# A change to a kernel

A Trainium2 kernel in Tile. Each change is traced through the code before it is run; then its result is given, and at the end why.

## The inputs

From the reference program:

~~~python
D_MODEL = 2048
BATCH = 1
SEQ = 256
DEPTH = 1
LRU_WIDTH = 2560
LRU_HEADS = 20
LRU_HEAD_DIM = LRU_WIDTH // LRU_HEADS
LRU_CONV = 4
LRU_CONV_LEFT = 2
LRU_C = 8.0
CONV_WIDTH = 2048
CONV_GROUPS = 16
SHORT_CONV = 3
SHORT_CONV_LEFT = 1
D_FF = 4 * D_MODEL
ALPHA = float((2 * DEPTH) ** 0.25)
BETA = float((8 * DEPTH) ** -0.25)
LN_EPS = 1e-5
SPLIT_SIZES = (LRU_WIDTH, CONV_WIDTH, CONV_WIDTH, CONV_WIDTH, D_MODEL, D_MODEL)
SPLIT_POINTS = tuple(int(v) for v in np.cumsum(SPLIT_SIZES)[:-1])
IN_COLS = int(sum(SPLIT_SIZES))
_first_inputs = first_inputs
_narrow_inputs = first_inputs
HEAD_DIM = 64
A_HEADS = 8
A_WIDTH = A_HEADS * HEAD_DIM
DILATED_PAIRS = ((128, 1), (512, 4), (2048, 16))
B_WIDTH = 512
CONV_WIDTH_2 = 31
C_Q_HEADS = 16
C_KV_HEADS = 2
C_WIDTH = C_Q_HEADS * HEAD_DIM
C_WINDOW = 128
MIX_WIDTH = A_WIDTH + B_WIDTH + C_WIDTH
IN_WIDTH = sum(IN_WIDTHS)
D_FF_2 = -(-(8 * D_MODEL) // (3 * 256)) * 256
BLOCK = 128
EPS = 1e-6
def setup_inputs(seed=0):
    out = dict(first_inputs(seed))
    for name, value in second_inputs(seed + 1).items():
        if name != "x":
            out[name + "_2"] = value
    return out
def setup_inputs(seed=0):
    import zlib
    import numpy as np
    out = dict(_drawn_inputs(seed))
    spreads = {}
    factors = {'mlp_b2': 8.0,
     'norm1_g_2': 8.0,
     'w_in_2': 8.0,
     'a_q_g_2': 8.0,
     'a_k_g_2': 8.0,
     'conv_w_2': 8.0,
     'conv_b_2': 200.0,
     'conv_ln_g_2': 200.0,
     'conv_ln_b_2': 200.0,
     'c_q_g_2': 8.0,
     'c_k_g_2': 8.0,
     'c_sinks_2': 21.434,
     'w_out_2': 8.0,
     'norm2_g_2': 8.0,
     'w_gate_2': 8.0,
     'w_up_2': 8.0,
     'w_down_2': 8.0}
    for name, (base, spread) in spreads.items():
        noise = np.random.default_rng([zlib.crc32(name.encode()), seed]).standard_normal(out[name].shape)
        drawn = base * np.exp(spread * noise) if base else spread * noise
        out[name] = __import__('jax').numpy.asarray(drawn.astype(out[name].dtype))
    for name, factor in factors.items():
        out[name] = (out[name] * factor).astype(out[name].dtype)
    return out
~~~

## The kernel

This version passes the check below. Parts that the changes do not touch are left out, as marked.

~~~python
# ... lines 1 to 3 stand in the diff
from concourse import mybir
from concourse._compat import with_exitstack
F32 = mybir.dt.float32
F32R = mybir.dt.float32r
AF = mybir.ActivationFunctionType
OP = mybir.AluOpType
AX = mybir.AxisListType
PSUM = bass.MemoryType.PSUM
S = 256
D = 2048
# ... lines 14 to 16 left out
ALPHA = float(2.0 ** 0.25)
LN_EPS = 1e-5
EPS = 1e-6
NEG = -1.0e30
_PV = [
# ... lines 22 to 25 left out
    ("aqg", 1), ("akg", 1), ("cqg", 1), ("ckg", 1), ("sink", 16),
# ... lines 27 to 33 left out
@with_exitstack
def two_blocks(ctx: ExitStack, tc, a, out):
    nc = tc.nc
    V, A, T = nc.vector, nc.scalar, nc.tensor
# ... lines 38 to 44 stand in the diff
    ident = consts.tile([128, 128], F32, name="ident")
    def pc(name, i=0):
        o = _OFF[name] + i
        return pv[:, o:o + 1]
    def pr(name):
        o = _OFF[name]
        return pv[:, o:o + dict(_PV)[name]]
    def evt(name="ev"):
        return ep.tile([128, 2, 512], F32, name=name, tag="ev")
    def trt(name="tr"):
# ... lines 55 to 87 stand in the diff
    def transpose_pair(ev, p):
        tp = trt("tp")
        v = tp.rearrange("p (h s) -> p h s", h=2)
        for h in range(2):
            for t in range(2):
                f = (2 * p + h) * 128
                T.transpose(v[:, h, t * 128:(t + 1) * 128], ev[:, t, f:f + 128], ident)
        return v
    def rsqrt(dst, src, mul, eps):
        V.tensor_scalar(dst, src, mul, eps, op0=OP.mult, op1=OP.add)
        A.activation(dst, dst, AF.Sqrt)
# ... lines 99 to 123 stand in the diff
    hpool = hp.enter_context(tc.tile_pool(name="H", bufs=1, side="right"))
    lp = ExitStack()
    lt = lp.enter_context(tc.tile_pool(name="lru", bufs=1))
    sp = lt.tile([128, 40], F32, name="sp")
    n8 = lt.tile([128, 40], F32, name="n8")
    p8 = lt.tile([128, 40], F32, name="p8")
    lam = pr("lam")
    z = lt.tile([128, 40], F32, name="spz")
    s1 = lt.tile([128, 40], F32, name="sps")
    s2 = lt.tile([128, 40], F32, name="sps2")
    V.tensor_scalar(z, lam, -1.0, None, op0=OP.mult)
    V.tensor_tensor(z, lam, z, OP.min)
    A.activation(z, z, AF.Exp)
    V.tensor_scalar(s1, z, 2.0, None, op0=OP.add)
    V.reciprocal(s1, s1)
# ... lines 139 to 141 left out
    V.tensor_scalar(sp, s2, 2.0 / (2 * NT + 1), 2.0 / (2 * NT - 1), op0=OP.mult, op1=OP.add)
    for n in range(NT - 2, -1, -1):
        V.tensor_mul(sp, sp, s2)
        V.tensor_scalar(sp, sp, 2.0 / (2 * n + 1), None, op0=OP.add)
    V.tensor_mul(sp, sp, s1)
    V.tensor_scalar(z, lam, -1.0, 0.0, op0=OP.mult, op1=OP.max)
    V.tensor_add(sp, sp, z)
# ... lines 149 to 232 stand in the diff
                V.scalar_tensor_tensor(v[:, h, 1:], tp[:, h, :S - 1], pc("scw", 3 * kt),
                                       v[:, h, 1:], OP.mult, OP.add)
                V.scalar_tensor_tensor(v[:, h, :S - 1], tp[:, h, 1:], pc("scw", 3 * kt + 2),
                                       v[:, h, :S - 1], OP.mult, OP.add)
            tb = transpose_pair(evb, p)
# ... lines 238 to 253 stand in the diff
        sg = evt("sg")
        A.activation(sg, ac1, AF.Sigmoid)
        V.tensor_mul(sg, sg, res[:, :, cbs(cb)])
        ac2 = acct()
        gemm(ac2, a["w_gc"][cb], xt)
        sh = evt("sh")
        A.activation(sh, ac2, AF.Sigmoid)
        ac3 = acct()
        gemm(ac3, a["w_conv_out"][cb], zt)
# ... lines 263 to 315 stand in the diff
            f = ap.tile([128, 2, 16, S], F32R, name="ff", tag="A", bufs=2)
# ... lines 317 to 328 stand in the diff
                    kt = 16 * q + 4 * b + 2 * p + h
                    A.activation(r[:, h], tp[:, h], AF.Relu, bias=pc("b1", kt))
# ... lines 331 to 344 stand in the diff
    mlp1(2)
# ... lines 346 to 361 stand in the diff
    def sumsq(cb):
        for t in range(2):
            jk = trt("jk")
            A.activation(jk, res[:, t, cbs(cb)], AF.Square, accum_out=ss4[:, t, cb:cb + 1])
    def rms(dst):
# ... lines 367 to 374 stand in the diff
    cm = tp_.tile([128, 3, 384], F32, name="cm")
    nc.sync.dma_start(cm, a["masks"])
# ... lines 377 to 384 stand in the diff
    gemm(acg, a["w_in2"][4], h2)
    eg = evt("eg")
# ... lines 387 to 395 stand in the diff
        A.copy(hb, tp)
        for h in range(2):
# ... lines 398 to 411 stand in the diff
        sb = st.tile([128, 6], F32, name="sb", tag="sb")
        mv = st.tile([128, 2], F32, name="mvb", tag="mv")
        rs = st.tile([128, 1], F32, name="rsb", tag="rs")
        V.bn_stats(sb, tk)
# ... lines 416 to 422 stand in the diff
        for h in range(2):
            ct = 2 * p + h
            A.activation(g[:, h], tp[:, h], AF.Sigmoid, scale=pc("clg", ct), bias=pc("clb", ct))
            A.activation(v[:, h], tp[:, h], AF.Identity, scale=pc("clg", ct), bias=pc("clb", ct))
# ... lines 427 to 432 stand in the diff
        for t in range(2):
            sv = sq[:, :64 * n]
            A.activation(sv, x[:, t, :64 * n], AF.Square)
            V.tensor_reduce(rr[:, t], sv.rearrange("p (h d) -> p h d", d=64), AX.X, OP.add)
        rsqrt(rr, rr, 1.0 / 64, EPS)
# ... lines 438 to 457 stand in the diff
                q = qT[b:b + 64, h // 2]
# ... lines 459 to 465 stand in the diff
                sms[h] = sm
            hh = slice(2 * g, 2 * g + 2)
            if sink is None:
                V.tensor_scalar(ngm[:, hh], mx[:, hh], -0.125, None, op0=OP.mult)
            else:
                V.scalar_tensor_tensor(ngm[:, hh], mx[:, hh], 0.125, bcast(sink[:, hh], 2), OP.mult, OP.max)
                V.tensor_scalar(ngm[:, hh], ngm[:, hh], -1.0, None, op0=OP.mult)
            for h in (2 * g, 2 * g + 1):
                sm = sms[h]
                for t, sl in ((0, slice(0, 128)), (1, slice(128, 384))):
                    if cnt is None:
                        A.activation(sm[:, sl], sm[:, sl], AF.Exp, scale=0.125, bias=ngm[:, h, t:t + 1],
                                     accum_out=den[:, h, t:t + 1])
                    else:
# ... lines 480 to 575 stand in the diff
    def gu(gi):
        if gi % 2 == 0:
            f = ap.tile([128, 2, 12, S], F32R, name="fd", tag="A", bufs=2)
        else:
            f = hp2.tile([128, 2, 12, S], F32R, name="fd", tag="H")
        ffd[gi] = f
# ... lines 582 to 587 stand in the diff
                V.scalar_tensor_tensor(sg[:, t], acg[:, t], rstd2[:, t:t + 1], sg[:, t], OP.mult, OP.mult)
            acu = acct()
            gemm(acu, a["w_up"][b], x3)
# ... lines 591 to 599 stand in the diff
            acc = acct()
            gemm(acc, a["w_down"][cb, b0:b1], ffd[gi])
            V.tensor_add(res[:, :, cbs(cb)], res[:, :, cbs(cb)], acc)
            if gi == 3:
                nc.sync.dma_start(out[:, :, cbs(cb)], res[:, :, cbs(cb)])
    gu(0)
    gu(1)
    down(0)
    gu(2)
    down(1)
# ... lines 610 to 615 stand in the diff
def _fm(v):
    v = np.asarray(v).reshape(-1)
    return v.reshape(-1, 128).T
def _layout(i):
# ... lines 620 to 622 left out
    r["x"] = x.reshape(2, 128, D).transpose(1, 0, 2)
    r["xT"] = x.T.reshape(4, 4, 128, S).transpose(0, 2, 1, 3)
    w = _wtile(i["w_in"])
    o = 0
    for name, n in (("w_lru", 5), ("w_cx", 4), ("w_cb", 4), ("w_cg", 4), ("w_gl", 4), ("w_gc", 4)):
# ... lines 628 to 634 stand in the diff
    r["w_in2"] = _wtile(w2[:, :3584])
    r["w_in2kv"] = w2[:, 3584:].reshape(4, 4, 128, 256).transpose(0, 2, 1, 3)
    r["w_out2"] = _wtile(i["w_out_2"][0])
# ... lines 638 to 640 left out
    r["rows"] = np.stack([i["ln1_g"], i["ln1_b"], i["mlp_b2"], i["ln2_g"], i["ln2_b"]])
    def inter(v):
        v = v.reshape(v.shape[0], -1, 128)
        return v.transpose(2, 1, 0).reshape(128, -1)
    p = {
        "lcw": inter(i["lru_conv_w"]), "lcb": _fm(i["lru_conv_b"]),
# ... lines 647 to 667 left out
def kernel(**inputs):
# ... lines 669 to 674 left out
    for name, v in _layout(inputs).items():
        arrays[f"in_{name}_dram"] = v
        args[name] = nc.dram_tensor(f"in_{name}_dram", v.shape, _mybir.dt.from_np(v.dtype),
                                    kind="ExternalInput").ap()
# ... lines 679 to 684 left out
~~~

## The check

Each version is built for the chip and then run in the instruction-level simulator with its race detector on. The run must end, and the outputs must be finite and agree with the reference within bounds. A version can fail by a data race, a semaphore race, a deadlock, NaN or inf, wrong values, a read of memory that it has not written, or a refusal by the build. The simulator fills memory that was never written with NaN and refuses most reads of bytes that still belong to an earlier tile. Tile gives a tile its slot at its first write; tiles of one tag take their slots in the order in which the code first writes them, while other ready work may be reordered; a deadlock over slots is found when the kernel is built. The race detector takes semaphore waits and drains, with what follows from them, as order. Queue order serves between TensorE's matmuls and transposes, except in the row-tile case below; on another engine it does not order a compute instruction's write after an earlier compute instruction's read, whatever the distance. It also counts as data races, when nothing orders them, two engines on one PSUM bank and 32-partition quadrant, reads included; two matmuls from different row tiles of one tiling mode into one bank and quadrant; and two Pool instructions in which different Q7 cores both read or both write the same 16 partitions, the cores being counted from each operand's start partition. A wait on an engine's compute instruction covers its earlier compute instructions. Most reads of SBUF or PSUM bytes last written under another tensor's name are refused, padding included.

## Change 1, to the kernel above

~~~diff
--- before.py
+++ after.py
@@ -1,3 +1,4 @@
+from collections import deque
 from contextlib import ExitStack
 import numpy as np
 import concourse.bass as bass
@@ -38,7 +39,7 @@
     consts = ctx.enter_context(tc.tile_pool(name="consts", bufs=1))
     wp = ctx.enter_context(tc.tile_pool(name="wp", bufs=1))
     ap = ctx.enter_context(tc.tile_pool(name="acts", bufs=1))
-    ep = ctx.enter_context(tc.tile_pool(name="ev", bufs=3))
+    ep = ctx.enter_context(tc.tile_pool(name="ev", bufs=4))
     st = ctx.enter_context(tc.tile_pool(name="stat", bufs=4))
     ps = ctx.enter_context(tc.tile_pool(name="ps", bufs=1, space=PSUM))
     pv = consts.tile([128, NPV], F32, name="pv")
@@ -55,33 +56,75 @@
         return ps.tile([128, 512], F32, name=name, tag="tr", bufs=4)
     def acct(name="acc"):
         return ps.tile([128, 2, 512], F32, name=name, tag="acc", bufs=2)
-    def wpiece(raw, h):
-        wh = wp.tile([128, 2, 512], F32R, name="wh", tag="wh", bufs=4)
-        wl = wp.tile([128, 2, 512], F32R, name="wl", tag="wl", bufs=4)
+    main_q, slow_q = deque(), deque()
+    def later(fn=None, act=None, ks=(), q=main_q):
+        q.append((fn, act, frozenset(ks)))
+    def step(q):
+        if q:
+            fn = q.popleft()[0]
+            if fn is not None:
+                fn()
+    def pump():
+        step(main_q)
+        step(slow_q)
+    def flush():
+        while main_q or slow_q:
+            pump()
+    def need(act, ks):
+        for q in (main_q, slow_q):
+            while any(p[1] is act and p[2].intersection(ks) for p in q):
+                step(q)
+    def wsplit(raw, cols=512):
+        with tc.high_priority(offset=200):
+            wh = wp.tile([128, 2, 512], F32R, name="wh", tag="wh", bufs=4)
+            wl = wp.tile([128, 2, 512], F32R, name="wl", tag="wl", bufs=4)
+            A.activation(wh[:, :, :cols], raw, AF.Copy)
+            V.tensor_sub(wl[:, :, :cols], raw, wh[:, :, :cols].bitcast(F32))
         return wh, wl
-    def gemm(acc, src, act, order=None, cols=512):
+    BOTH = (0, 1)
+    def gemm(acc, src, act, order=None, cols=512, cut=None, mid=None, fine=False):
         n = src.shape[0]
-        order = order or range(n)
-        for ci, c in enumerate(order):
-            with tc.high_priority(offset=400):
-                raw = wp.tile([128, 4, 512], F32, name="raw", tag="raw", bufs=3)
-                nc.sync.dma_start(raw[:, :, :cols], src[c])
-            for h in range(2):
-                with tc.high_priority(offset=200):
-                    wh, wl = wpiece(raw, h)
-                    A.activation(wh[:, :, :cols], raw[:, 2 * h:2 * h + 2, :cols], AF.Copy)
-                    V.tensor_sub(wl[:, :, :cols], raw[:, 2 * h:2 * h + 2, :cols],
-                                 wh[:, :, :cols].bitcast(F32))
-                for i in range(2):
-                    k = 4 * c + 2 * h + i
-                    first = ci == 0 and h == 0 and i == 0
-                    last = ci == n - 1 and h == 1 and i == 1
-                    for t in range(2):
-                        xh = act[:, 0, k, t * 128:(t + 1) * 128]
-                        xl = act[:, 1, k, t * 128:(t + 1) * 128]
-                        T.matmul(acc[:, t, :cols], xh, wh[:, i, :cols], start=first, stop=False)
-                        T.matmul(acc[:, t, :cols], xh, wl[:, i, :cols], start=False, stop=False)
-                        T.matmul(acc[:, t, :cols], xl, wh[:, i, :cols], start=False, stop=last)
+        order = list(order or range(n))
+        np_ = 2 * n
+        plan = [(p, BOTH) for p in range(np_)]
+        if cut == "tail":
+            plan = plan[:-4] + [(p, (t,)) for t in BOTH for p in range(np_ - 4, np_)]
+        elif cut == "head":
+            plan = [(p, (t,)) for t in BOTH for p in range(4)] + plan[4:]
+        raws, pieces = {}, {}
+        for si, (p, ts) in enumerate(plan):
+            c = order[p // 2]
+            h = p % 2
+            if c not in raws:
+                with tc.high_priority(offset=400):
+                    raw = wp.tile([128, 4, 512], F32, name="raw", tag="raw", bufs=3)
+                    if fine and p == 0:
+                        nc.sync.dma_start(raw[:, :2, :cols], src[c][:, :2])
+                        nc.sync.dma_start(raw[:, 2:, :cols], src[c][:, 2:])
+                    else:
+                        nc.sync.dma_start(raw[:, :, :cols], src[c])
+                    raws[c] = raw
+            if p not in pieces:
+                pieces[p] = wsplit(raws[c][:, 2 * h:2 * h + 2, :cols], cols)
+            wh, wl = pieces[p]
+            k0 = 4 * c + 2 * h
+            need(act, [(k, t) for k in (k0, k0 + 1) for t in ts])
+            for i in range(2):
+                k = k0 + i
+                first = p == 0 and i == 0
+                last = p == np_ - 1 and i == 1
+                for t in ts:
+                    xh = act[:, 0, k, t * 128:(t + 1) * 128]
+                    xl = act[:, 1, k, t * 128:(t + 1) * 128]
+                    T.matmul(acc[:, t, :cols], xh, wh[:, i, :cols], start=first, stop=False)
+                    T.matmul(acc[:, t, :cols], xh, wl[:, i, :cols], start=False, stop=False)
+                    T.matmul(acc[:, t, :cols], xl, wh[:, i, :cols], start=False, stop=last)
+            if mid is not None and si == len(plan) - 5:
+                mid()
+            else:
+                pump()
+    def kk(k0, n=2):
+        return [(k, t) for k in range(k0, k0 + n) for t in BOTH]
     def split(hi, lo, src):
         A.activation(hi, src, AF.Copy)
         V.tensor_sub(lo, src, hi.bitcast(F32))
@@ -99,25 +142,23 @@
         V.reciprocal(dst, dst)
     def bcast(vec, n):
         return vec[:, :, None].to_broadcast([128, vec.shape[1], n])
-    def bnorm(zz, stats, eps):
-        for t in range(2):
-            mv = st.tile([128, 2], F32, name="mv", tag="mv")
-            V.bn_aggr(mv, stats[:, t])
-            rs = st.tile([128, 1], F32, name="rs", tag="rs")
-            rsqrt(rs, mv[:, 1:2], 1.0, eps)
-            for cb in range(4):
-                sl = zz[:, t, cb * 512:(cb + 1) * 512]
-                V.tensor_scalar(sl, sl, mv[:, 0:1], rs, op0=OP.subtract, op1=OP.mult)
-    def rows(name, i, cb):
+    def rows(i, cb):
         return bass.AP(tensor=a["rows"].tensor, offset=a["rows"].offset + i * D + cb * 512,
                        ap=[[0, 128], [1, 512]])
+    def row2(v):
+        return v[:, None, :].to_broadcast([128, 2, 512])
+    def cbs(cb):
+        return slice(cb * 512, (cb + 1) * 512)
     xt = ap.tile([128, 2, 16, S], F32R, name="xt", tag="A", bufs=2)
-    for c in range(4):
-        with tc.high_priority(offset=600):
+    def load_x(c):
+        with tc.high_priority(offset=500):
             raw = wp.tile([128, 4, 512], F32, name="raw", tag="raw", bufs=3)
             rv = raw[:, :, :S]
             nc.sync.dma_start(rv, a["xT"][c])
             split(xt[:, 0, 4 * c:4 * c + 4], xt[:, 1, 4 * c:4 * c + 4], rv)
+    load_x(0)
+    for c in range(1, 4):
+        later(lambda c=c: load_x(c), xt, kk(4 * c, 4))
     nc.sync.dma_start(pv, a["pv"])
     nc.sync.dma_start(ident, a["ident"])
     hp = ExitStack()
@@ -149,84 +190,76 @@
     V.tensor_scalar(n8, sp, -8.0, None, op0=OP.mult)
     V.tensor_scalar(p8, sp, 8.0, None, op0=OP.mult)
     hs = hpool.tile([128, 2, 20, S], F32R, name="hs", tag="H")
-    def lru_pair(ev, wh, wl, blk, p):
-        tp = transpose_pair(ev, p)
-        u = lt.tile([128, 2, S], F32, name="u", tag="u", bufs=2)
-        us = lt.tile([128, 2, 2, S], F32R, name="us", tag="us", bufs=1)
-        for h in range(2):
-            kt = 4 * blk + 2 * p + h
-            A.activation(u[:, h], tp[:, h], AF.Identity, scale=pc("lcw", 4 * kt + 2), bias=pc("lcb", kt))
-            for k, d in ((0, 2), (1, 1)):
-                V.scalar_tensor_tensor(u[:, h, d:], tp[:, h, :S - d], pc("lcw", 4 * kt + k),
-                                       u[:, h, d:], OP.mult, OP.add)
-            V.scalar_tensor_tensor(u[:, h, :S - 1], tp[:, h, 1:], pc("lcw", 4 * kt + 3),
-                                   u[:, h, :S - 1], OP.mult, OP.add)
-        split(us[:, 0], us[:, 1], u)
-        R = lt.tile([128, 2, 2, S], F32, name="R", tag="R", bufs=1)
-        I = lt.tile([128, 2, 2, S], F32, name="I", tag="I", bufs=1)
-        B = lt.tile([128, 2, 2, S], F32, name="B", tag="B", bufs=1)
-        for h in range(2):
-            kt = 4 * blk + 2 * p + h
-            for d in range(2):
-                gp = trt("gp")
-                for g in range(2):
-                    o = gp[:, g * S:(g + 1) * S]
-                    f = (2 * d + g) * 128
-                    T.matmul(o, wh[:, h, f:f + 128], us[:, 0, h], start=True, stop=False)
-                    T.matmul(o, wh[:, h, f:f + 128], us[:, 1, h], start=False, stop=False)
-                    T.matmul(o, wl[:, h, f:f + 128], us[:, 0, h], start=False, stop=True)
-                A.activation(R[:, h, d], gp[:, :S], AF.Sigmoid, bias=pc("ba", 2 * kt + d))
-                A.activation(I[:, h, d], gp[:, S:], AF.Sigmoid, bias=pc("bx", 2 * kt + d))
-        V.tensor_mul(I, I, u[:, :, None, :].to_broadcast([128, 2, 2, S]))
-        for h in range(2):
-            kt = 4 * blk + 2 * p + h
-            for d in range(2):
-                q = 2 * kt + d
-                A.activation(B[:, h, d], R[:, h, d], AF.Tanh, scale=p8[:, q:q + 1])
-                A.activation(R[:, h, d], R[:, h, d], AF.Exp, scale=n8[:, q:q + 1])
-        M = lt.tile([128, 2, 2, S], F32, name="M", tag="M", bufs=1)
-        V.tensor_mul(M, R, R)
-        V.scalar_tensor_tensor(B.rearrange("p h d s -> p (h d s)"), M.rearrange("p h d s -> p (h d s)"),
-                               1.0, B.rearrange("p h d s -> p (h d s)"), OP.add, OP.mult)
-        A.activation(B, B, AF.Sqrt)
-        V.tensor_mul(B, B, I)
-        for h in range(2):
-            V.tensor_tensor_scan(M[:, h, 0], R[:, h, 0], B[:, h, 0], 0.0, OP.mult, OP.add)
-            V.tensor_tensor_scan(M[:, h, 1, ::-1], R[:, h, 1, ::-1], B[:, h, 1, ::-1], 0.0,
-                                 OP.mult, OP.add)
-        V.tensor_add(u, M[:, :, 0], M[:, :, 1])
+    def lru_pair(ev, blk, p):
+        s = {}
         k0 = 4 * blk + 2 * p
-        split(hs[:, 0, k0:k0 + 2], hs[:, 1, k0:k0 + 2], u)
-    for blk in range(5):
-        acc = acct()
-        gemm(acc, a["w_lru"][blk], xt)
-        ev = evt()
-        A.copy(ev, acc)
-        with tc.high_priority(offset=200):
-            raw = wp.tile([128, 4, 512], F32, name="raw", tag="raw", bufs=3)
-            nc.sync.dma_start(raw, a["w_gates"][blk])
-        for p in range(2):
-            wh, wl = wpiece(raw, p)
-            A.activation(wh, raw[:, 2 * p:2 * p + 2], AF.Copy)
-            V.tensor_sub(wl, raw[:, 2 * p:2 * p + 2], wh.bitcast(F32))
-            lru_pair(ev, wh, wl, blk, p)
-    zt = ap.tile([128, 2, 16, S], F32R, name="zt", tag="A", bufs=2)
-    vp = lp.enter_context(tc.tile_pool(name="vt", bufs=2))
-    for j in range(4):
-        acx = acct()
-        gemm(acx, a["w_cx"][j], xt)
-        evx = evt("evx")
-        A.copy(evx, acx)
-        acg = acct()
-        gemm(acg, a["w_cg"][j], xt)
-        V.tensor_mul(evx, evx, acg)
-        acb = acct()
-        gemm(acb, a["w_cb"][j], xt)
-        evb = evt("evb")
-        A.copy(evb, acb)
-        for p in range(2):
+        def conv():
+            tp = transpose_pair(ev, p)
+            u = s["u"] = lt.tile([128, 2, S], F32, name="u", tag="u", bufs=2)
+            us = s["us"] = lt.tile([128, 2, 2, S], F32R, name="us", tag="us", bufs=2)
+            for h in range(2):
+                kt = k0 + h
+                A.activation(u[:, h], tp[:, h], AF.Identity, scale=pc("lcw", 4 * kt + 2), bias=pc("lcb", kt))
+                for k, d in ((0, 2), (1, 1)):
+                    V.scalar_tensor_tensor(u[:, h, d:], tp[:, h, :S - d], pc("lcw", 4 * kt + k),
+                                           u[:, h, d:], OP.mult, OP.add)
+                V.scalar_tensor_tensor(u[:, h, :S - 1], tp[:, h, 1:], pc("lcw", 4 * kt + 3),
+                                       u[:, h, :S - 1], OP.mult, OP.add)
+            split(us[:, 0], us[:, 1], u)
+        def gates():
+            with tc.high_priority(offset=400):
+                raw = wp.tile([128, 4, 512], F32, name="raw", tag="raw", bufs=3)
+                nc.sync.dma_start(raw[:, :2], a["w_gates"][2 * blk + p])
+            wh, wl = wsplit(raw[:, :2])
+            us = s["us"]
+            R = s["R"] = lt.tile([128, 2, 2, S], F32, name="R", tag="R", bufs=1)
+            I = s["I"] = lt.tile([128, 2, 2, S], F32, name="I", tag="I", bufs=1)
+            for h in range(2):
+                for d in range(2):
+                    q = 2 * (k0 + h) + d
+                    gp = trt("gp")
+                    for g in range(2):
+                        o = gp[:, g * S:(g + 1) * S]
+                        f = (2 * d + g) * 128
+                        T.matmul(o, wh[:, h, f:f + 128], us[:, 0, h], start=True, stop=False)
+                        T.matmul(o, wh[:, h, f:f + 128], us[:, 1, h], start=False, stop=False)
+                        T.matmul(o, wl[:, h, f:f + 128], us[:, 0, h], start=False, stop=True)
+                    A.activation(R[:, h, d], gp[:, :S], AF.Sigmoid, bias=pc("ba", q))
+                    A.activation(I[:, h, d], gp[:, S:], AF.Sigmoid, bias=pc("bx", q))
+        def decay():
+            R, I, u = s["R"], s["I"], s["u"]
+            B = s["B"] = lt.tile([128, 2, 2, S], F32, name="B", tag="B", bufs=1)
+            M = s["M"] = lt.tile([128, 2, 2, S], F32, name="M", tag="M", bufs=1)
+            V.tensor_mul(I, I, u[:, :, None, :].to_broadcast([128, 2, 2, S]))
+            for h in range(2):
+                for d in range(2):
+                    q = 2 * (k0 + h) + d
+                    A.activation(B[:, h, d], R[:, h, d], AF.Tanh, scale=p8[:, q:q + 1])
+                    A.activation(R[:, h, d], R[:, h, d], AF.Exp, scale=n8[:, q:q + 1])
+            V.tensor_mul(M, R, R)
+            bv = B.rearrange("p h d s -> p (h d s)")
+            V.scalar_tensor_tensor(bv, M.rearrange("p h d s -> p (h d s)"), 1.0, bv, OP.add, OP.mult)
+            A.activation(B, B, AF.Sqrt)
+            V.tensor_mul(B, B, I)
+        def scan():
+            R, B, M, u = s["R"], s["B"], s["M"], s["u"]
+            for h in range(2):
+                V.tensor_tensor_scan(M[:, h, 0], R[:, h, 0], B[:, h, 0], 0.0, OP.mult, OP.add)
+                V.tensor_tensor_scan(M[:, h, 1, ::-1], R[:, h, 1, ::-1], B[:, h, 1, ::-1], 0.0,
+                                     OP.mult, OP.add)
+            V.tensor_add(u, M[:, :, 0], M[:, :, 1])
+            split(hs[:, 0, k0:k0 + 2], hs[:, 1, k0:k0 + 2], u)
+        later(conv, ev, (0,))
+        later()
+        later()
+        later(gates)
+        later()
+        later(decay)
+        later(scan, hs, kk(k0))
+    def conv_pair(evx, evb, j, p):
+        def go():
             tp = transpose_pair(evx, p)
-            v = vp.tile([128, 2, S], F32, name="v", tag="v")
+            v = lt.tile([128, 2, S], F32, name="v", tag="v", bufs=2)
             for h in range(2):
                 kt = 4 * j + 2 * p + h
                 A.activation(v[:, h], tp[:, h], AF.Identity, scale=pc("scw", 3 * kt + 1), bias=pc("scb", kt))
@@ -238,16 +271,46 @@
             V.tensor_mul(v, v, tb)
             k0 = 4 * j + 2 * p
             split(zt[:, 0, k0:k0 + 2], zt[:, 1, k0:k0 + 2], v)
-    lp.close()
-    rp = ctx.enter_context(tc.tile_pool(name="res", bufs=1))
-    res = rp.tile([128, 2, D], F32, name="res")
-    def cbs(cb):
-        return slice(cb * 512, (cb + 1) * 512)
+        later(go, zt, kk(4 * j + 2 * p), slow_q)
+    zt = None
+    evx = {}
+    for s_ in "L0 x0 g0 L1 b0 x1 L2 g1 b1 L3 x2 g2 L4 b2 x3 g3 b3".split():
+        kind, j = s_[0], int(s_[1])
+        if s_ == "x0":
+            zt = ap.tile([128, 2, 16, S], F32R, name="zt", tag="A", bufs=2)
+        acc = acct()
+        gemm(acc, a[{"L": "w_lru", "x": "w_cx", "g": "w_cg", "b": "w_cb"}[kind]][j], xt, fine=(s_ == "L0"))
+        if kind == "L":
+            ev = evt()
+            A.copy(ev, acc)
+            lru_pair(ev, j, 0)
+            lru_pair(ev, j, 1)
+        elif kind == "x":
+            evx[j] = evt("evx")
+            A.copy(evx[j], acc)
+        elif kind == "g":
+            V.tensor_mul(evx[j], evx[j], acc)
+        else:
+            evb = evt("evb")
+            A.copy(evb, acc)
+            conv_pair(evx[j], evb, j, 0)
+            conv_pair(evx[j], evb, j, 1)
     for cb in range(4):
         acc = acct()
         gemm(acc, a["w_lru_out"][cb], hs)
+        if cb == 0:
+            flush()
+            lp.close()
+            rp = ctx.enter_context(tc.tile_pool(name="res", bufs=1))
+            res = rp.tile([128, 2, D], F32, name="res")
         V.tensor_copy(res[:, :, cbs(cb)], acc)
+    nt = ctx.enter_context(tc.tile_pool(name="nt", bufs=3))
     mt = hpool.tile([128, 2, 16, S], F32R, name="mt", tag="H")
+    def to_lhs(ev, p, dst, k0, q=main_q):
+        def go():
+            tp = transpose_pair(ev, p)
+            split(dst[:, 0, k0:k0 + 2], dst[:, 1, k0:k0 + 2], tp)
+        later(go, dst, kk(k0), q)
     for cb in range(4):
         ac1 = acct()
         gemm(ac1, a["w_gl"][cb], xt)
@@ -263,53 +326,77 @@
         V.tensor_mul(sh, sh, ac3)
         V.tensor_add(sg, sg, sh)
         for p in range(2):
-            tp = transpose_pair(sg, p)
-            k0 = 4 * cb + 2 * p
-            split(mt[:, 0, k0:k0 + 2], mt[:, 1, k0:k0 + 2], tp)
+            to_lhs(sg, p, mt, 4 * cb + 2 * p)
     stats = consts.tile([128, 2, 4, 6], F32, name="stats")
+    warm = consts.tile([128, 1], F32, name="warm")
+    def warm_sqrt():
+        A.activation(warm, ident[:, 0:1], AF.Sqrt)
+    def ln_token(t, dst, gs, bs):
+        mv = st.tile([128, 2], F32, name="mv", tag="mv")
+        rs = st.tile([128, 2], F32, name="rs", tag="rs")
+        V.bn_aggr(mv, stats[:, t])
+        rsqrt(rs[:, 0:1], mv[:, 1:2], 1.0, LN_EPS)
+        V.scalar_tensor_tensor(rs[:, 1:2], mv[:, 0:1], -1.0, rs[:, 0:1], OP.mult, OP.mult)
+        for cb in range(4):
+            sl = res[:, t, cbs(cb)]
+            if cb % 2:
+                A.activation(sl, sl, AF.Identity, scale=rs[:, 0:1], bias=rs[:, 1:2])
+            else:
+                V.tensor_scalar(sl, sl, mv[:, 0:1], rs[:, 0:1], op0=OP.subtract, op1=OP.mult)
+        def group(q):
+            tp = trt("tp").rearrange("p (k s) -> p k s", k=4)
+            tmp = nt.tile([128, 4, 128], F32, name="tmp", tag="tmp")
+            for k in range(4):
+                kt = 4 * q + k
+                T.transpose(tp[:, k], res[:, t, kt * 128:(kt + 1) * 128], ident)
+            for k in range(4):
+                kt = 4 * q + k
+                if k % 2:
+                    V.tensor_scalar(tmp[:, k], tp[:, k], gs(kt), bs(kt), op0=OP.mult, op1=OP.add)
+                else:
+                    A.activation(tmp[:, k], tp[:, k], AF.Identity, scale=gs(kt), bias=bs(kt))
+            o = slice(t * 128, (t + 1) * 128)
+            split(dst[:, 0, 4 * q:4 * q + 4, o], dst[:, 1, 4 * q:4 * q + 4, o], tmp)
+        for q in range(4):
+            later(lambda q=q: group(q), dst, [(k, t) for k in range(4 * q, 4 * q + 4)])
+    def affine_rows(cb, ig, ib, ia, alpha, then=None):
+        r = evt("rw")
+        nc.sync.dma_start(r[:, 0], rows(ig, cb))
+        nc.sync.dma_start(r[:, 1], rows(ib, cb))
+        if ia is not None:
+            r2 = evt("rw2")
+            nc.sync.dma_start(r2[:, 0], rows(ia, cb))
+            V.tensor_scalar(r[:, 0], r[:, 0], alpha, None, op0=OP.mult)
+            V.scalar_tensor_tensor(r[:, 1], r[:, 1], alpha, r2[:, 0], OP.mult, OP.add)
+        zz = res[:, :, cbs(cb)]
+        V.tensor_mul(zz, zz, row2(r[:, 0]))
+        V.tensor_add(zz, zz, row2(r[:, 1]))
+        if then is not None:
+            then(cb)
+    warm_sqrt()
+    h1 = ap.tile([128, 2, 16, S], F32R, name="h1", tag="A", bufs=2)
+    g1, b1 = (lambda kt: pc("ln1g", kt)), (lambda kt: pc("ln1b", kt))
     for cb in range(4):
         xr = evt("xr")
         nc.sync.dma_start(xr, a["x"][:, :, cbs(cb)])
         acc = acct()
-        gemm(acc, a["w_o"][cb], mt)
-        for t in range(2):
+        def fin(t):
             V.scalar_tensor_tensor(res[:, t, cbs(cb)], xr[:, t], ALPHA, acc[:, t], OP.mult, OP.add)
             V.bn_stats(stats[:, t, cb], res[:, t, cbs(cb)])
-    bnorm(res, stats, LN_EPS)
-    def norm_transposed(dst, gname, bname, sc=None, bi=None):
-        for k in range(8):
-            tp = trt("tp").rearrange("p (h s) -> p h s", h=2)
-            tmp = nt.tile([128, 2, S], F32, name="tmp", tag="tmp")
-            for h in range(2):
-                kt = 2 * k + h
-                for t in range(2):
-                    T.transpose(tp[:, h, t * 128:(t + 1) * 128], res[:, t, kt * 128:(kt + 1) * 128], ident)
-                g = pc(gname, kt) if sc is None else sc[:, kt:kt + 1]
-                b = pc(bname, kt) if bi is None else bi[:, kt:kt + 1]
-                if h == 0:
-                    A.activation(tmp[:, h], tp[:, h], AF.Identity, scale=g, bias=b)
-                else:
-                    V.tensor_scalar(tmp[:, h], tp[:, h], g, b, op0=OP.mult, op1=OP.add)
-            split(dst[:, 0, 2 * k:2 * k + 2], dst[:, 1, 2 * k:2 * k + 2], tmp)
-    nt = ctx.enter_context(tc.tile_pool(name="nt", bufs=2))
-    h1 = ap.tile([128, 2, 16, S], F32R, name="h1", tag="A", bufs=2)
-    norm_transposed(h1, "ln1g", "ln1b")
-    def row2(v):
-        return v[:, None, :].to_broadcast([128, 2, 512])
-    def affine_rows(ig, ib, ia, alpha):
-        for cb in range(4):
-            r = evt("rw")
-            nc.sync.dma_start(r[:, 0], rows("rows", ig, cb))
-            nc.sync.dma_start(r[:, 1], rows("rows", ib, cb))
-            if ia is not None:
-                r2 = evt("rw2")
-                nc.sync.dma_start(r2[:, 0], rows("rows", ia, cb))
-                V.tensor_scalar(r[:, 0], r[:, 0], alpha, None, op0=OP.mult)
-                V.scalar_tensor_tensor(r[:, 1], r[:, 1], alpha, r2[:, 0], OP.mult, OP.add)
-            zz = res[:, :, cbs(cb)]
-            V.tensor_mul(zz, zz, row2(r[:, 0]))
-            V.tensor_add(zz, zz, row2(r[:, 1]))
-    affine_rows(0, 1, 2, ALPHA)
+        def mid():
+            flush()
+            fin(0)
+            ln_token(0, h1, g1, b1)
+        if cb < 3:
+            gemm(acc, a["w_o"][cb], mt)
+            fin(0)
+            fin(1)
+        else:
+            gemm(acc, a["w_o"][cb], mt, cut="tail", mid=mid)
+            fin(1)
+            ln_token(1, h1, g1, b1)
+    for cb in range(4):
+        later(lambda cb=cb: affine_rows(cb, 0, 1, 2, ALPHA), res, (cb,))
     ffq = {}
     def mlp1(q):
         if q % 2 == 0:
@@ -317,12 +404,8 @@
         else:
             f = hpool.tile([128, 2, 16, S], F32R, name="ff", tag="H")
         ffq[q] = f
-        for b in range(4):
-            acc = acct()
-            gemm(acc, a["mlp_w1"][4 * q + b], h1)
-            ev = evt()
-            A.copy(ev, acc)
-            for p in range(2):
+        def act(ev, b, p):
+            def go():
                 tp = transpose_pair(ev, p)
                 r = nt.tile([128, 2, S], F32, name="r", tag="tmp")
                 for h in range(2):
@@ -331,14 +414,34 @@
                 V.tensor_mul(r, r, r)
                 k0 = 4 * b + 2 * p
                 split(f[:, 0, k0:k0 + 2], f[:, 1, k0:k0 + 2], r)
+            later(go, f, kk(4 * b + 2 * p))
+        for b in range(4):
+            acc = acct()
+            gemm(acc, a["mlp_w1"][4 * q + b], h1, cut="head" if q == b == 0 else None)
+            ev = evt()
+            A.copy(ev, acc)
+            act(ev, b, 0)
+            act(ev, b, 1)
     def mlp2(q):
         for cb in range(4):
             acc = acct()
-            gemm(acc, a["mlp_w2"][cb, 4 * q:4 * q + 4], ffq[q])
-            for t in range(2):
+            need(res, (cb,))
+            def fin(t):
                 V.tensor_add(res[:, t, cbs(cb)], res[:, t, cbs(cb)], acc[:, t])
                 if q == 3:
                     V.bn_stats(stats[:, t, cb], res[:, t, cbs(cb)])
+            def mid():
+                flush()
+                fin(0)
+                ln_token(0, h2, g2, b2)
+            if q == 3 and cb == 3:
+                gemm(acc, a["mlp_w2"][cb, 4 * q:4 * q + 4], ffq[q], cut="tail", mid=mid)
+                fin(1)
+                ln_token(1, h2, g2, b2)
+            else:
+                gemm(acc, a["mlp_w2"][cb, 4 * q:4 * q + 4], ffq[q])
+                fin(0)
+                fin(1)
     mlp1(0)
     mlp1(1)
     mlp2(0)
@@ -346,16 +449,14 @@
     mlp2(1)
     mlp1(3)
     mlp2(2)
-    mlp2(3)
-    bnorm(res, stats, LN_EPS)
+    warm_sqrt()
     gsc = consts.tile([128, 16], F32, name="gsc")
     gbi = consts.tile([128, 16], F32, name="gbi")
     V.tensor_mul(gsc, pr("ln2g"), pr("n1"))
     V.tensor_mul(gbi, pr("ln2b"), pr("n1"))
+    g2, b2 = (lambda kt: gsc[:, kt:kt + 1]), (lambda kt: gbi[:, kt:kt + 1])
     h2 = ap.tile([128, 2, 16, S], F32R, name="h2", tag="A", bufs=2)
-    norm_transposed(h2, None, None, gsc, gbi)
-    affine_rows(3, 4, None, 1.0)
-    hp.close()
+    mlp2(3)
     ss4 = consts.tile([128, 2, 4], F32, name="ss4")
     rstd1 = consts.tile([128, 2], F32, name="rstd1")
     rstd2 = consts.tile([128, 2], F32, name="rstd2")
@@ -367,8 +468,12 @@
         V.tensor_reduce(dst, ss4, AX.X, OP.add)
         rsqrt(dst, dst, 1.0 / D, EPS)
     for cb in range(4):
-        sumsq(cb)
-    rms(rstd1)
+        later(lambda cb=cb: affine_rows(cb, 3, 4, None, 1.0, sumsq), res, (cb,))
+    later(lambda: rms(rstd1), rstd1, (0,))
+    acu = acct()
+    gemm(acu, a["w_in2"][3], h2, cut="head")
+    flush()
+    hp.close()
     at = ExitStack()
     tp_ = at.enter_context(tc.tile_pool(name="attn", bufs=1, side="right"))
     mix = ap.tile([128, 2, 16, S], F32R, name="mix", tag="A", bufs=2)
@@ -377,8 +482,6 @@
     def evac(ev, acc, cols=512):
         for t in range(2):
             A.activation(ev[:, t, :cols], acc[:, t, :cols], AF.Identity, scale=rstd1[:, t:t + 1])
-    acu = acct()
-    gemm(acu, a["w_in2"][3], h2)
     eu = evt("eu")
     evac(eu, acu)
     acg = acct()
@@ -387,9 +490,8 @@
     for t in range(2):
         A.activation(eg[:, t], acg[:, t], AF.Sigmoid, scale=rstd1[:, t:t + 1])
     V.tensor_mul(eu, eu, eg)
-    ey = evt("ey")
     yc = []
-    for p in range(2):
+    def b_start(p):
         tp = transpose_pair(eu, p)
         hb = tp_.tile([128, 2, S], F32, name="hb", tag="hb", bufs=2)
         y = tp_.tile([128, 2, S], F32, name="yb", tag="yb", bufs=2)
@@ -398,14 +500,13 @@
             ct = 2 * p + h
             A.activation(y[:, h], tp[:, h], AF.Identity, scale=pc("cw", 31 * ct + 30), bias=pc("cb", ct))
         yc.append((hb, y))
-    for p in range(2):
+    def b_taps(p, h, ds):
         hb, y = yc[p]
-        for h in range(2):
-            ct = 2 * p + h
-            for d in range(1, 31):
-                V.scalar_tensor_tensor(y[:, h, d:], hb[:, h, :S - d], pc("cw", 31 * ct + 30 - d),
-                                       y[:, h, d:], OP.mult, OP.add)
-    for t in range(2):
+        ct = 2 * p + h
+        for d in ds:
+            V.scalar_tensor_tensor(y[:, h, d:], hb[:, h, :S - d], pc("cw", 31 * ct + 30 - d),
+                                   y[:, h, d:], OP.mult, OP.add)
+    def b_norm(ey, t):
         tk = trt("tk")
         for ct in range(4):
             T.transpose(tk[:, ct * 128:(ct + 1) * 128], yc[ct // 2][1][:, ct % 2, t * 128:(t + 1) * 128], ident)
@@ -416,7 +517,7 @@
         V.bn_aggr(mv, sb)
         rsqrt(rs, mv[:, 1:2], 1.0, EPS)
         V.tensor_scalar(ey[:, t], tk, mv[:, 0:1], rs, op0=OP.subtract, op1=OP.mult)
-    for p in range(2):
+    def b_out(ey, p):
         tp = transpose_pair(ey, p)
         v = tp_.tile([128, 2, S], F32, name="vb", tag="hb", bufs=2)
         g = tp_.tile([128, 2, S], F32, name="gb", tag="yb", bufs=2)
@@ -427,6 +528,21 @@
         V.tensor_mul(v, v, g)
         k0 = 4 + 2 * p
         split(mix[:, 0, k0:k0 + 2], mix[:, 1, k0:k0 + 2], v)
+    later(lambda: b_start(0))
+    later(lambda: b_start(1))
+    ey = tp_.tile([128, 2, 512], F32, name="ey")
+    later(q=slow_q)
+    later(q=slow_q)
+    later(q=slow_q)
+    for p in range(2):
+        for h in range(2):
+            for d in range(1, 31, 3):
+                later(lambda p=p, h=h, d=d: b_taps(p, h, range(d, d + 3)), q=slow_q)
+    for t in range(2):
+        later(lambda t=t: b_norm(ey, t), q=slow_q)
+    for p in range(2):
+        later(q=slow_q)
+        later(lambda p=p: b_out(ey, p), mix, kk(4 + 2 * p), slow_q)
     def headnorm(x, n):
         sq = trt("sq")
         rr = st.tile([128, 2, n], F32, name="rr", tag="rr")
@@ -438,20 +554,18 @@
         for t in range(2):
             xv = x[:, t, :64 * n].rearrange("p (h d) -> p h d", d=64)
             V.tensor_mul(xv, xv, bcast(rr[:, t], 64))
-    def qkT(x, gname, name):
-        o = tp_.tile([128, 4, S], F32, name=name, tag=name, bufs=1)
+    def qkT(x, gname, o):
         for p in range(2):
-            tp = transpose_pair(x, p)
-            A.activation(o[:, 2 * p:2 * p + 2], tp, AF.Copy, scale=1.0) if gname is None else \
+            def go(p=p):
+                tp = transpose_pair(x, p)
                 A.activation(o[:, 2 * p:2 * p + 2], tp, AF.Identity, scale=pc(gname), bias=0.0)
-        return o
+            later(go)
     def attend(qT, keyT, vv, kts_out, mask, cnt, sink):
         mx = st.tile([128, 8, 2], F32, name="mx", tag="mx", bufs=2)
         ngm = st.tile([128, 8, 2], F32, name="ngm", tag="ngm", bufs=2)
         den = st.tile([128, 8, 2], F32, name="den", tag="den", bufs=2)
-        ot = evt("ot")
         sms = {}
-        for g in range(4):
+        def score(g):
             for h in (2 * g, 2 * g + 1):
                 b = 64 * (h % 2)
                 sc = trt("sc")
@@ -459,7 +573,7 @@
                 k = keyT(h)
                 T.matmul(sc[:, :128], q[:, :128], k[:, :128], start=True, stop=True)
                 T.matmul(sc[:, 128:384], q[:, 128:], k, start=True, stop=True)
-                sm = tp_.tile([128, 384], F32, name="sm", tag="sm", bufs=4)
+                sm = tp_.tile([128, 384], F32, name="sm", tag="sm", bufs=6)
                 V.tensor_add(sm, sc[:, :384], mask)
                 V.tensor_reduce(mx[:, h, 0:1], sm[:, :128], AX.X, OP.max)
                 V.tensor_reduce(mx[:, h, 1:2], sm[:, 128:], AX.X, OP.max)
@@ -480,96 +594,114 @@
                         A.activation(sm[:, sl], sm[:, sl], AF.Exp, scale=0.125, bias=ngm[:, h, t:t + 1])
                         V.scalar_tensor_tensor(sm[:, sl], sm[:, sl], 1.0, cnt[:, sl], OP.mult, OP.mult,
                                                accum_out=den[:, h, t:t + 1])
+        def probs(g):
+            for h in (2 * g, 2 * g + 1):
+                sm = sms[h]
                 pt = trt("pt")
                 for c in range(3):
                     T.transpose(pt[:, c * 128:(c + 1) * 128], sm[:, c * 128:(c + 1) * 128], ident)
-                pT = tp_.tile([128, 384], F32, name="pT", tag="pT", bufs=16)
+                pT = tp_.tile([128, 384], F32, name="pT", tag="pT", bufs=8)
                 A.copy(pT, pt[:, :384])
                 sms[h] = pT
-        for t in range(2):
-            po = trt("po")
-            for h in range(8):
-                o = po[:, 64 * h:64 * h + 64]
-                if t == 0:
-                    T.matmul(o, sms[h][:, :128], vv(h, 0), start=True, stop=True)
-                else:
-                    T.matmul(o, sms[h][:, 128:256], vv(h, 0), start=True, stop=False)
-                    T.matmul(o, sms[h][:, 256:384], vv(h, 1), start=False, stop=True)
-            if t == 0:
-                if sink is not None:
-                    ek = st.tile([128, 8, 2], F32, name="ek", tag="ek", bufs=2)
-                    V.tensor_add(ek, ngm, bcast(sink, 2))
-                    A.activation(ek, ek, AF.Exp)
-                    V.tensor_add(den, den, ek)
-                V.reciprocal(den, den)
-            ov = ot[:, t].rearrange("p (h d) -> p h d", d=64)
-            V.tensor_mul(ov, po.rearrange("p (h d) -> p h d", d=64), bcast(den[:, :, t], 64))
-        for p in range(2):
-            tp = transpose_pair(ot, p)
+        def values():
+            ot = sms["o"] = evt("ot")
+            if sink is not None:
+                ek = st.tile([128, 8, 2], F32, name="ek", tag="ek", bufs=2)
+                V.tensor_add(ek, ngm, bcast(sink, 2))
+                A.activation(ek, ek, AF.Exp)
+                V.tensor_add(den, den, ek)
+            V.reciprocal(den, den)
+            for t in range(2):
+                po = trt("po")
+                for h in range(8):
+                    o = po[:, 64 * h:64 * h + 64]
+                    if t == 0:
+                        T.matmul(o, sms[h][:, :128], vv(h, 0), start=True, stop=True)
+                    else:
+                        T.matmul(o, sms[h][:, 128:256], vv(h, 0), start=True, stop=False)
+                        T.matmul(o, sms[h][:, 256:384], vv(h, 1), start=False, stop=True)
+                ov = ot[:, t].rearrange("p (h d) -> p h d", d=64)
+                V.tensor_mul(ov, po.rearrange("p (h d) -> p h d", d=64), bcast(den[:, :, t], 64))
+        def heads_out(p):
+            tp = transpose_pair(sms["o"], p)
             k0 = kts_out + 2 * p
             split(mix[:, 0, k0:k0 + 2], mix[:, 1, k0:k0 + 2], tp)
+        for kind, g in (("s", 0), ("s", 1), ("x", 0), ("s", 2), ("x", 1), ("s", 3), ("x", 2), ("-", 0), ("x", 3)):
+            later({"s": lambda g=g: score(g), "x": lambda g=g: probs(g), "-": None}[kind])
+        later(values)
+        for p in range(2):
+            later(lambda p=p: heads_out(p), mix, kk(kts_out + 2 * p))
     acc = acct()
     gemm(acc, a["w_in2kv"], h2, cols=256)
     ek_ = evt("ek")
     evac(ek_, acc, 256)
-    headnorm(ek_, 2)
     cv = tp_.tile([128, 2, 128], F32, name="cv")
-    V.tensor_copy(cv, ek_[:, :, 128:256])
     kd = tp_.tile([128, 2, 2, 128], F32, name="kd")
-    for t in range(2):
+    ckT = tp_.tile([128, 2, S], F32, name="ckT")
+    def ck1(ek_=ek_):
+        headnorm(ek_, 2)
+        V.tensor_copy(cv, ek_[:, :, 128:256])
+        for t in range(2):
+            for j in range(2):
+                V.tensor_copy(kd[:, t, j].rearrange("p (r d) -> p r d", r=2),
+                              ek_[:, t, None, 64 * j:64 * j + 64].to_broadcast([128, 2, 64]))
+    def ck2():
+        tp = trt("tp").rearrange("p (h s) -> p h s", h=2)
         for j in range(2):
-            V.tensor_copy(kd[:, t, j].rearrange("p (r d) -> p r d", r=2),
-                          ek_[:, t, None, 64 * j:64 * j + 64].to_broadcast([128, 2, 64]))
-    ckT = tp_.tile([128, 2, S], F32, name="ckT")
-    tp = trt("tp").rearrange("p (h s) -> p h s", h=2)
-    for j in range(2):
-        for t in range(2):
-            T.transpose(tp[:, j, t * 128:(t + 1) * 128], kd[:, t, j], ident)
-    A.activation(ckT, tp, AF.Identity, scale=pc("ckg"), bias=0.0)
+            for t in range(2):
+                T.transpose(tp[:, j, t * 128:(t + 1) * 128], kd[:, t, j], ident)
+        A.activation(ckT, tp, AF.Identity, scale=pc("ckg"), bias=0.0)
+    later(ck1)
+    later()
+    later(ck2)
+    def q_block(i, gname, name, bufs):
+        acc = acct()
+        gemm(acc, a["w_in2"][i], h2)
+        e = evt("e" + name)
+        evac(e, acc)
+        later(lambda: headnorm(e, 8))
+        later()
+        o = tp_.tile([128, 4, S], F32, name=name, tag=name, bufs=bufs)
+        qkT(e, gname, o)
+        return o
     for b in range(2):
-        acc = acct()
-        gemm(acc, a["w_in2"][5 + b], h2)
-        eq = evt("eq")
-        evac(eq, acc)
-        headnorm(eq, 8)
-        qT = qkT(eq, "cqg", "qT")
+        qT = q_block(5 + b, "cqg", "qT", 2)
         attend(qT, lambda h, b=b: ckT[64 * (h % 2):64 * (h % 2) + 64, b],
                lambda h, kt, b=b: cv[:, kt, 64 * b:64 * b + 64],
                8 + 4 * b, cm[:, 2], None, pr("sink")[:, 8 * b:8 * b + 8])
-    acc = acct()
-    gemm(acc, a["w_in2"][0], h2)
-    eq = evt("eq")
-    evac(eq, acc)
-    headnorm(eq, 8)
-    qT = qkT(eq, "aqg", "qT")
-    acc = acct()
-    gemm(acc, a["w_in2"][1], h2)
-    ek_ = evt("ek")
-    evac(ek_, acc)
-    headnorm(ek_, 8)
-    kT = qkT(ek_, "akg", "kT")
+    qT = q_block(0, "aqg", "qT", 2)
+    kT = q_block(1, "akg", "kT", 1)
+    av = tp_.tile([128, 2, 512], F32, name="av")
+    attend(qT, lambda h, kT=kT: kT[64 * (h % 2):64 * (h % 2) + 64, h // 2],
+           lambda h, t: av[:, t, 64 * h:64 * h + 64],
+           0, cm[:, 0], cm[:, 1], None)
     acc = acct()
     gemm(acc, a["w_in2"][2], h2)
-    av = tp_.tile([128, 2, 512], F32, name="av")
     evac(av, acc)
-    attend(qT, lambda h: kT[64 * (h % 2):64 * (h % 2) + 64, h // 2],
-           lambda h, t: av[:, t, 64 * h:64 * h + 64],
-           0, cm[:, 0], cm[:, 1], None)
-    at.close()
     x3 = ap.tile([128, 2, 16, S], F32R, name="x3", tag="A", bufs=2)
+    def x3_pair(cb, p):
+        def go():
+            tp = transpose_pair(res[:, :, cbs(cb)], p)
+            tmp = nt.tile([128, 2, S], F32, name="tmp", tag="tmp")
+            k0 = 4 * cb + 2 * p
+            for h in range(2):
+                if h:
+                    V.tensor_scalar(tmp[:, h], tp[:, h], pc("n2", k0 + h), None, op0=OP.mult)
+                else:
+                    A.activation(tmp[:, h], tp[:, h], AF.Copy, scale=pc("n2", k0 + h))
+            split(x3[:, 0, k0:k0 + 2], x3[:, 1, k0:k0 + 2], tmp)
+        later(go, x3, kk(4 * cb + 2 * p))
     for cb in range(4):
         acc = acct()
         gemm(acc, a["w_out2"][cb], mix, (2, 3, 1, 0))
+        if cb == 0:
+            flush()
+            at.close()
         V.tensor_add(res[:, :, cbs(cb)], res[:, :, cbs(cb)], acc)
-        sumsq(cb)
-        for p in range(2):
-            tp = transpose_pair(res[:, :, cbs(cb)], p)
-            tmp = nt.tile([128, 2, S], F32, name="tmp", tag="tmp")
-            for h in range(2):
-                A.activation(tmp[:, h], tp[:, h], AF.Copy, scale=pc("n2", 4 * cb + 2 * p + h))
-            k0 = 4 * cb + 2 * p
-            split(x3[:, 0, k0:k0 + 2], x3[:, 1, k0:k0 + 2], tmp)
-    rms(rstd2)
+        x3_pair(cb, 0)
+        x3_pair(cb, 1)
+        later(lambda cb=cb: sumsq(cb))
+    later(lambda: rms(rstd2), rstd2, (0,))
     hp2 = ctx.enter_context(tc.tile_pool(name="H2", bufs=1, side="right"))
     ffd = {}
     groups = [(0, 3), (3, 6), (6, 9), (9, 11)]
@@ -582,6 +714,7 @@
         for b in range(*groups[gi]):
             acg = acct()
             gemm(acg, a["w_gate"][b], x3)
+            need(rstd2, (0,))
             sg = evt("sg")
             for t in range(2):
                 A.activation(sg[:, t], acg[:, t], AF.Sigmoid, scale=rstd2[:, t:t + 1])
@@ -591,9 +724,7 @@
             for t in range(2):
                 V.scalar_tensor_tensor(sg[:, t], acu[:, t], rstd2[:, t:t + 1], sg[:, t], OP.mult, OP.mult)
             for p in range(2):
-                tp = transpose_pair(sg, p)
-                k0 = 4 * (b - groups[gi][0]) + 2 * p
-                split(f[:, 0, k0:k0 + 2], f[:, 1, k0:k0 + 2], tp)
+                to_lhs(sg, p, f, 4 * (b - groups[gi][0]) + 2 * p)
     def down(gi):
         b0, b1 = groups[gi]
         for cb in range(4):
@@ -610,6 +741,7 @@
     gu(3)
     down(2)
     down(3)
+    flush()
 def _wtile(w):
     k, c = w.shape
     return w.reshape(k // 512, 4, 128, c // 512, 512).transpose(3, 0, 2, 1, 4)
@@ -628,7 +760,7 @@
         r[name] = w[o:o + n]
         o += n
     g = np.stack([i["lru_w_a"], i["lru_w_x"]], 1)
-    r["w_gates"] = g.transpose(2, 3, 0, 1, 4).reshape(5, 4, 128, 512).transpose(0, 2, 1, 3)
+    r["w_gates"] = g.transpose(2, 3, 0, 1, 4).reshape(10, 2, 128, 512).transpose(0, 2, 1, 3)
     for name in ("w_lru_out", "w_conv_out", "w_o", "mlp_w1", "mlp_w2"):
         r[name] = _wtile(i[name])
     w2 = i["w_in_2"][0]
~~~

### Trace

1. Hunks in order.
- Import of `deque`. `ev` goes from 3 to 4 slots.
- `wpiece` becomes `wsplit`. `gemm` gains `cut`, `mid`, `fine`, plus the queues `main_q`, `slow_q` with `pump`, `need`, `flush` (tags wh, wl, raw, acc).
- `bnorm` goes; `rows` loses a parameter; x chunks 1 to 3 are deferred.
- `lru_pair` is cut into conv, gates, decay, scan; `us` gets 2 slots; `v` moves into `lt`; the LRU and conv gemms interleave.
- `lp.close()` moves into the `w_lru_out` loop; `nt` gets 3 slots; `to_lhs` is deferred.
- `ln_token`, `warm_sqrt` and deferred `affine_rows` replace `norm_transposed`.
- mlp1 defers its work, and mlp1 and mlp2 use head and tail cuts. `hp.close()` follows the `w_in2[3]` gemm.
- Attention and the conv branch are deferred: sm 6, pT 8, qT 2, own `ey`. x3 and rstd2 are deferred, with a final `flush()`.
- `w_gates` is reshaped to 10 blocks.

2. `gemm`, plain, n=4: np_=8, one step per piece. `first` is p=0, i=0 and `last` is p=7, i=1, once per t. `acc[:, t]` is 512 fp32, one 2 KiB bank, so each t has its own accumulation group. The Trainium skill's PSUM page says a start clears bits over the output's whole bank only; the other t is untouched.

3. Tail cut, n=4: the plan is p=0..3 for both t, then p=4..7 for t=0, then p=4..7 for t=1, 12 entries. `si == len(plan) - 5` is si=7, meaning p=7, t=0, which has just issued its stop. `mid` then runs `fin(0)` on `acc[:, 0]`, complete, while t=1 still writes another bank. Pieces 4 to 7 hold all four wh and wl slots. Does `mid` ask for a fifth? Only `gates` calls `wsplit` from a queue, and those were flushed before `res` existed. The t=1 matmuls wait on no new piece, so no cycle.

4. Head cut: p=0..3 for t=0, then for t=1, then p=4. The fifth wh needs piece 0's t=1 matmul, earlier in code. That matmul needs the t=1 `group` items; `need(act, [(k, t) ...])` emits them before it. They use `tr` and `tmp` only. Closed.

5. Queues at the start: load_x(1..3) are queued under xt keys. L0 step 0 reads k=0,1, written by load_x(0); its pump emits load_x(1), and step 2 needs k=4,5, present. The raw ring of 3 sees each tile's readers emitted soon after its DMA. `fine` writes raw in two halves, each before its read.

6. LRU: each pair queues 7 entries, 14 per L. After L0, x0 pumps 8 (pair 0 complete, pair 1's conv) and g0 the other 6. R, I, B, M have one slot, and the FIFO finishes pair 0's scan before pair 1's conv. Live ev tiles at evb0's first write: evx0 and evb0; L1's ev had its second conv at b0's eighth pump. The last L4 is followed by four gemms, 32 pumps. No ev cycle over four slots.

7. Gates operands: only `raw[:, :2]` is loaded and only that is passed to `wsplit`. `reshape(10, 2, 128, 512)` at index 2*blk+p names heads 4*blk+2p and the next, the old half `2 * p:2 * p + 2`. `zt` is assigned at x0, before the first `conv_pair`, so the key and the closure name the same tile.

8. `lp.close()`: the `w_lru_out` gemm needs hs keys, so scans are emitted; `flush()` empties both queues before the close. `res` is opened after. No deferred function still names an `lt` tile.

9. LayerNorm: `fin(0)` for cb=3 fills the last `stats[:, 0]`, then `bn_aggr`. Even cb computes (x-m)*r; odd cb computes x*r + (-m*r), the same value. `group` transposes un-affined `res`; `affine_rows` changes `res` in place. The order in main_q is groups t=0, groups t=1, affine, so the reads come first. mlp2 adds only after `need(res, (cb,))`. In `mlp2(3)`, `h2`, `g2`, `b2` are bound before the call. `fin` and `mid` are called within their own iteration, so late binding of cb does no harm. `warm` reads ident, 0 or 1.

10. Tag A order: xt, zt, h1, ff0, ff2, h2, mix, x3, fd0, fd2. ff2 first writes in mlp1(2), after mlp2(0) read ff0. h2 first writes in mlp2(3), after mlp1(3), h1's last reader. x3 follows the last h2 gemm. Tag H: hs, mt, ff1, ff3; ff3's first write follows mlp2(1). No first write precedes its slot's last reader in code.

11. Second block: rstd1 comes from the pumps of the `w_in2[3]` gemm, before `evac`. The slow queue has 3 blanks, 40 tap items, 2 norms and 4 entries for output, 49. Taps begin at the kv gemm's fourth pump, after both `yc.append` calls. The `range(1, 31, 3)` starts 1..28 cover 1..30.

12. Does `values` of the last attend read `av` before `evac(av, acc)`? Each q block queues 4, each attend 12; each gemm pumps 8. Entering gemm 6: 16; entering gemm 0: 24; entering gemm 1: 32; entering gemm 2: 24+4+12 = 40.

13. Step 12's counts are wrong, as pops were not subtracted. Entering gemm 6: 16, leaving 8. Add 16: 24 entering gemm 0, leaving 16. Add 4: 20 entering gemm 1, leaving 12. Add 16: 28 entering gemm 2. Its 8 pumps end attend 1 (x1, s3, x2, blank, x3, values, two outputs). Still queued: q0's four, k's four, attend A. So `values` of A comes after `evac(av, acc)`. h2 has no pending key that `need` could use to run ahead.

14. Slots there: scores go s0 s1 x0 s2 x1 s3 x2 x3, at most four sm live of six. Eight pT per attend are read in `values` before the next attend's first pT. qT has two slots, three tiles, FIFO. ot is first written with one eq live. `w_out2` in order (2,3,1,0): k 8..15 are out; k 4..7 pull slow_q; k 0..3 pull main_q. `flush()` precedes `at.close()`.

15. x3 and rstd2: `need(x3 ...)` precedes the w_gate matmuls, and `need(rstd2, (0,))` precedes the first Sigmoid. sumsq reads `res` before any `down` add, since rms stands behind it. fd items key on the same f that `down` passes.

16. Space, attention phase, bytes per partition. wp 57344, A 65536, ev 16384, res 16384, nt 6144: 161792. attn: cm 4608, hb 4096, yb 4096, ey 4096, cv 1024, kd 2048, ckT 2048, qT 8192, kT 4096, av 4096, sm 9216, pT 12288: 59904. Sum 221696. pv's length is partly left out; the visible names suggest about 600 columns, 2400, so consts and stat add about 4.5 KB: about 226200. The former phase was 155648+60928 = 216576, also about 221000 with constants. That exceeds 208 KiB (212992), so the passing build does not keep the 16 KiB scratch that the Trainium skill's SBUF page lists. Against 224 KiB (229376) about 3 KB remain. The lines that would show a reserve are left out. The LRU phase, 57344+65536+16384+40960+33728 = 213952, is below the former attention peak.

17. Weighing: no access runs ahead of its writer, no slot cycle appears, and the arithmetic is unchanged. The riskiest new access is the late read of `av`, closed by the count in step 13. What remains open is the roughly 3 KB space margin, with refusal by the build as the alternative. The forecast is a pass.

Verdict before the run: it passes the check (chance of passing: 80 in 100).

### Result

The version passed the check.

## Why change 1 passed

A near version was refused by the build:

~~~text
ValueError: I-12001: Engine Pool is invalid for TensorScalarPtr instruction. Must be DVE. A scalar_tensor_tensor runs only on the Vector engine (DVE), and the compiler refuses the program. Use nc.vector.scalar_tensor_tensor
  line 69, in pump: step(slow_q)
  line 66, in step: fn()
  line 539, in b_pool: b_taps(1, h, range(1, 31), nc.gpsimd)
  line 507, in b_taps: eng.scalar_tensor_tensor(y[:, h, d:], hb[:, h, :S - d], pc("cw", 31 * ct + 30 - d),
~~~

From that version to this one:

~~~diff
--- before.py
+++ after.py
@@ -296,5 +296,4 @@
             conv_pair(evx[j], evb, j, 0)
             conv_pair(evx[j], evb, j, 1)
-    rp = ctx.enter_context(tc.tile_pool(name="res", bufs=1))
     for cb in range(4):
         acc = acct()
@@ -303,4 +302,5 @@
             flush()
             lp.close()
+            rp = ctx.enter_context(tc.tile_pool(name="res", bufs=1))
             res = rp.tile([128, 2, D], F32, name="res")
         V.tensor_copy(res[:, :, cbs(cb)], acc)
@@ -501,10 +501,10 @@
             A.activation(y[:, h], tp[:, h], AF.Identity, scale=pc("cw", 31 * ct + 30), bias=pc("cb", ct))
         yc.append((hb, y))
-    def b_taps(p, h, ds, eng):
+    def b_taps(p, h, ds):
         hb, y = yc[p]
         ct = 2 * p + h
         for d in ds:
-            eng.scalar_tensor_tensor(y[:, h, d:], hb[:, h, :S - d], pc("cw", 31 * ct + 30 - d),
-                                     y[:, h, d:], OP.mult, OP.add)
+            V.scalar_tensor_tensor(y[:, h, d:], hb[:, h, :S - d], pc("cw", 31 * ct + 30 - d),
+                                   y[:, h, d:], OP.mult, OP.add)
     def b_norm(ey, t):
         tk = trt("tk")
@@ -535,11 +535,8 @@
     later(q=slow_q)
     later(q=slow_q)
-    def b_pool():
+    for p in range(2):
         for h in range(2):
-            b_taps(1, h, range(1, 31), nc.gpsimd)
-    later(b_pool, q=slow_q)
-    for h in range(2):
-        for d in range(1, 31, 3):
-            later(lambda h=h, d=d: b_taps(0, h, range(d, d + 3), V), q=slow_q)
+            for d in range(1, 31, 3):
+                later(lambda p=p, h=h, d=d: b_taps(p, h, range(d, d + 3)), q=slow_q)
     for t in range(2):
         later(lambda t=t: b_norm(ey, t), q=slow_q)
~~~

The easiest place to break was the rewritten convolution, whose 120 taps are spread through the slow queue in groups of three. The change moves the taps into a helper `b_taps(p, h, ds)` and writes `V.scalar_tensor_tensor(y[:, h, d:], ...)`, so every tap stays on the Vector engine.

The near version passed an engine in: `b_taps(1, h, range(1, 31), nc.gpsimd)` with `eng.scalar_tensor_tensor`. Its build stopped with "Engine Pool is invalid for TensorScalarPtr instruction. Must be DVE." The rule comes from that message, not from a skill page: `scalar_tensor_tensor` runs only on the Vector engine. The reported fault was an illegal engine; the message names neither ordering nor space. The same diff also moves the opening of the `res` pool behind `lp.close()`, and the message says nothing of that line.

The deferral also had to keep each read behind its writer. `need` emits the pending producers of the operand's k-tiles before the matmuls that read them. `flush()` runs before `lp.close()`, `hp.close()` and `at.close()`, so no deferred function runs after its pool is gone. `av` carries no key, so only the queue count protects it. Entering `gemm(acc, a["w_in2"][2], h2)` 28 items are queued in `main_q`, and its 8 pumps finish the second `attend`. The last `values` therefore comes after `evac(av, acc)`. The pass agrees with this for the simulator; a run on the chip is not run.

The trace in hindsight. The forecast was right. Step 13 decided it, with the closes in steps 8 and 14.

Step 12 is false: "entering gemm 2: 24+4+12 = 40"; the value is 28, as step 13 corrects. Its "entering gemm 1: 32" is false too; the value is 20.

Step 14 is false twice. "ot is first written with one eq live" fails for the second `attend`: its `ot` comes during gemm 2, with both later q and k tiles live, three of four slots. "k 4..7 pull slow_q" is false: six gemms of 8 pumps pop 48 of 49 entries, and the first pump of `w_out2` takes the last.

Step 11 checked the taps' order, but no step checked their engine. Step 16's constants were a guess from left-out lines; the pass settles that the space fits.

To carry over. When a change spreads a helper's instructions over queues, check that each instruction is still on an engine the build allows, and count the pops between an unkeyed read and the line that writes its operand.
